# A change to a kernel

A Trainium2 kernel in raw Bass for eight cores. Each change is traced through the code before it is run; then its result is given, and at the end why.

## The reference

~~~python
import jax, jax.numpy as jnp
from jax import lax
import numpy as np
D_MODEL = 2048
BATCH = 2
SEQ = 4096
DEPTH = 1
CHUNK = 64
SGU_BLOCK = 128
D_SGU = D_MODEL // 2
SGU_HEADS = 8
SGU_HEAD_DIM = D_SGU // SGU_HEADS
D_POOL = D_MODEL // 2
POOL_WINDOWS = (2, 4, 8, 16)
POOL_GROUPS = len(POOL_WINDOWS)
POOL_GROUP_DIM = D_POOL // POOL_GROUPS
D_FF = -(-8 * D_MODEL // (3 * 256)) * 256
D_IN = 2 * D_SGU + D_POOL + 2 * D_MODEL
EPS = 1e-6
kernel_name = "hybrid_sgu_pool_gated_block"
def rms_norm(x, g):
    xf = x.astype(jnp.float32)
    y = xf * lax.rsqrt(jnp.mean(xf * xf, axis=-1, keepdims=True) + EPS)
    return (y * g.astype(jnp.float32)).astype(x.dtype)
def layer_norm(x, g, b):
    xf = x.astype(jnp.float32)
    mu = jnp.mean(xf, axis=-1, keepdims=True)
    xc = xf - mu
    y = xc * lax.rsqrt(jnp.mean(xc * xc, axis=-1, keepdims=True) + EPS)
    return (y * g.astype(jnp.float32) + b.astype(jnp.float32)).astype(x.dtype)
def sgu_mixer(u, v, ln_g, ln_b, w_s, b_s):
    bsz, s, _ = v.shape
    nb = s // SGU_BLOCK
    v = layer_norm(v, ln_g, ln_b)
    idx = jnp.arange(SGU_BLOCK)
    mask = (idx[:, None] // CHUNK) >= (idx[None, :] // CHUNK)
    w = jnp.where(mask[None], w_s, 0)
    vb = v.reshape(bsz, nb, SGU_BLOCK, SGU_HEADS, SGU_HEAD_DIM)
    mixed = jnp.einsum('hij,bnjhd->bnihd', w, vb) + b_s.T[None, None, :, :, None]
    return u * mixed.reshape(bsz, s, D_SGU)
def pool_mixer(p, w_pool, scale):
    bsz, s, _ = p.shape
    pf = p.astype(jnp.float32)
    c = jnp.cumsum(pf, axis=1)
    count = jnp.arange(1, s + 1, dtype=jnp.float32)
    means = []
    for gi, w in enumerate(POOL_WINDOWS):
        cg = c[..., gi * POOL_GROUP_DIM:(gi + 1) * POOL_GROUP_DIM]
        lag = jnp.pad(cg[:, :s - w], ((0, 0), (w, 0), (0, 0)))
        means.append((cg - lag) / jnp.minimum(count, w)[None, :, None])
    pooled = (jnp.concatenate(means, axis=-1) - pf).astype(p.dtype)
    pooled = pooled.reshape(bsz, s, POOL_GROUPS, POOL_GROUP_DIM)
    y = jnp.einsum('bsgc,gcd->bsgd', pooled, w_pool).reshape(bsz, s, D_POOL)
    return y * scale
def setup_inputs(seed: int = 0) -> dict:
    key = jax.random.key(seed)
    ks = jax.random.split(key, 20)
    f32 = jnp.float32
    def nrm(k, shape, fan_in):
        return jax.random.normal(k, shape, f32) * (fan_in ** -0.5)
    def gain(k, shape):
        return 1.0 + 0.02 * jax.random.normal(k, shape, f32)
    L = DEPTH
    return {
        "x": jax.random.normal(ks[0], (BATCH, SEQ, D_MODEL), f32),
        "norm1_pre": gain(ks[1], (L, D_MODEL)),
        "w_in": nrm(ks[2], (L, D_MODEL, D_IN), D_MODEL),
        "v_ln_g": gain(ks[3], (L, D_SGU)),
        "v_ln_b": 0.02 * jax.random.normal(ks[4], (L, D_SGU), f32),
        "sgu_w": nrm(ks[5], (L, SGU_HEADS, SGU_BLOCK, SGU_BLOCK), SGU_BLOCK),
        "sgu_b": gain(ks[6], (L, SGU_HEADS, SGU_BLOCK)),
        "pool_w": nrm(ks[7], (L, POOL_GROUPS, POOL_GROUP_DIM, POOL_GROUP_DIM), POOL_GROUP_DIM),
        "pool_scale": gain(ks[8], (L, D_POOL)),
        "w_a_out": nrm(ks[9], (L, D_SGU, D_MODEL), D_SGU),
        "w_b_out": nrm(ks[10], (L, D_POOL, D_MODEL), D_POOL),
        "w_mix_out": nrm(ks[11], (L, D_MODEL, D_MODEL), D_MODEL),
        "norm1_post": gain(ks[12], (L, D_MODEL)),
        "norm2_pre": gain(ks[13], (L, D_MODEL)),
        "w_ffn_gate": nrm(ks[14], (L, D_MODEL, D_FF), D_MODEL),
        "w_ffn_up": nrm(ks[15], (L, D_MODEL, D_FF), D_MODEL),
        "w_ffn_down": nrm(ks[16], (L, D_FF, D_MODEL), D_FF),
        "norm2_post": gain(ks[17], (L, D_MODEL)),
    }
def reference(x, norm1_pre, w_in, v_ln_g, v_ln_b, sgu_w, sgu_b, pool_w, pool_scale,
              w_a_out, w_b_out, w_mix_out, norm1_post, norm2_pre, w_ffn_gate,
              w_ffn_up, w_ffn_down, norm2_post):
    s1 = D_SGU
    s2 = 2 * D_SGU
    s3 = s2 + D_POOL
    s4 = s3 + D_MODEL
    for l in range(DEPTH):
        h = rms_norm(x, norm1_pre[l])
        z = jnp.einsum('bsd,de->bse', h, w_in[l])
        uv = jax.nn.gelu(z[..., :s2], approximate=False)
        u, v = uv[..., :s1], uv[..., s1:]
        p = z[..., s2:s3]
        gate_a = jax.nn.sigmoid(z[..., s3:s4])
        gate_b = jax.nn.sigmoid(z[..., s4:])
        y_a = sgu_mixer(u, v, v_ln_g[l], v_ln_b[l], sgu_w[l], sgu_b[l])
        y_b = pool_mixer(p, pool_w[l], pool_scale[l])
        merged = (gate_a * jnp.einsum('bsc,cd->bsd', y_a, w_a_out[l])
                  + gate_b * jnp.einsum('bsc,cd->bsd', y_b, w_b_out[l]))
        mix_out = jnp.einsum('bsd,de->bse', merged, w_mix_out[l])
        x = x + rms_norm(mix_out, norm1_post[l])
        h = rms_norm(x, norm2_pre[l])
        hid = (jax.nn.silu(jnp.einsum('bsd,df->bsf', h, w_ffn_gate[l]))
               * jnp.einsum('bsd,df->bsf', h, w_ffn_up[l]))
        ffn_out = jnp.einsum('bsf,fd->bsd', hid, w_ffn_down[l])
        x = x + rms_norm(ffn_out, norm2_post[l])
    return x
~~~

## The kernel

This version passes the check below. Parts that the changes do not touch are left out, as marked.

~~~python
import contextlib
import numpy as np
import ml_dtypes
import concourse.bass as bass
import concourse.mybir as mybir
from concourse.bass_utils import run_bass_kernel_spmd
F32 = mybir.dt.float32
BF16 = mybir.dt.bfloat16
U8 = mybir.dt.uint8
AF = mybir.ActivationFunctionType
ALU = mybir.AluOpType
ESZ = {F32: 4, BF16: 2, U8: 1}
D = 2048
DS = 1024
DFF = 5632
NFC = DFF // 128
EPS = 1e-6
NCORES = 8
TOK = 1024
HT = 512
HALO = 16
ARENA_BYTES = 212736
GRAN = 256
class Op:
    __slots__ = ("eng", "fn", "R", "W", "dma", "group", "deps", "signal", "sem", "sigval", "key", "after", "idx")
    def __init__(self, eng, fn, R, W, dma, group):
        self.eng, self.fn, self.R, self.W, self.dma, self.group = eng, fn, R, W, dma, group
        self.deps = []
        self.signal = False
        self.sem = None
        self.sigval = 0
        self.key = None
        self.after = []
        self.idx = -1
class Sched:
    def __init__(self, nc):
        self.nc = nc
        self.ops = []
# ... lines 39 to 54 left out
        for st, cnt in dims:
            span += (cnt - 1) * abs(st)
        lo = off * es
        hi = (off + span) * es
# ... lines 59 to 66 left out
        for st, cnt in outer:
# ... lines 68 to 79 left out
    def add(self, eng, fn, reads=(), writes=(), dma=False, group=None, after=()):
        R, W = [], []
        for x in reads:
            R.extend(self.res(x))
        for x in writes:
            W.extend(self.res(x))
        op = Op(eng, fn, R, W, dma, group)
        if dma:
            op.key = group if group is not None else ("k", eng) + tuple(W[0])
        op.after = list(after)
        op.idx = len(self.ops)
        self.ops.append(op)
        return op
# ... lines 93 to 134 left out
    def emit(self, sems_ctx):
# ... lines 136 to 152 left out
        for op in self.ops:
            if op.dma and op.group is not None:
                op.sigval = group_total[op.sem]
        semh = {}
# ... lines 157 to 160 left out
        for op in self.ops:
            per_eng.setdefault(op.eng, []).append(op)
        def run(engname, e):
            waited = {}
            for op in per_eng.get(engname, []):
                need = {}
                for d in op.deps:
                    dop = self.ops[d]
                    if need.get(dop.sem, 0) < dop.sigval:
                        need[dop.sem] = dop.sigval
                for s, v in need.items():
                    if waited.get(s, 0) < v:
                        e.wait_ge(semh[s], v)
                        waited[s] = v
                if op.fn is None:
                    continue
                ins = op.fn(e)
                if op.signal:
                    ins.then_inc(semh[op.sem], 16 if op.dma else 1)
        return run
K = 1024
def build_program():
    nc = bass.Bass("TRN2", target_bir_lowering=False)
    def din(name, shape, dt=F32):
        return nc.dram_tensor(name, list(shape), dt, kind="ExternalInput").ap()
    x_ext = din("x_ext", [TOK, D])
    w_v = din("w_v", [2, 128, 16, 512])
    w_u = din("w_u", [8, 128, 16, 128])
    xT = din("xT", [16, 128, HALO + TOK])
    w_pA = din("w_pA", [16, 128, 512])
    w_pB = din("w_pB", [4, 128, 16, 128])
    w_gab = din("w_gab", [16, 128, 48, 128])
    w_pool = din("w_pool", [128, 4, 2, 256])
    w_mix = din("w_mix", [4, 128, 16, 512])
    w_gu = din("w_gu", [NFC, 128, 32, 128])
    w_dn = din("w_dn", [4, 11, 128, 4, 512])
    sgwT_d = din("sgwT", [128, 8, 128])
    sgub_d = din("sgub", [128, 8, 128])
    gp1_d = din("gp1", [128, D])
    gp2_d = din("gp2", [128, D])
    g2_d = din("g2", [128, D])
    tab_d = din("tab", [128, 128])
    ident_d = din("ident", [128, 128], BF16)
    out_d = nc.dram_tensor("out", [TOK, D], F32, kind="ExternalOutput").ap()
    x1_d = [nc.dram_tensor(f"x1_{t}", [128, D], F32, kind="Internal").ap() for t in range(8)]
    with contextlib.ExitStack() as es:
        arena_t = es.enter_context(nc.sbuf_tensor("arena", [128, ARENA_BYTES], U8))
        psum_t = es.enter_context(nc.psum_tensor("psum", [128, 8, 512], F32))
        S = Sched(nc)
        def at(off, nbytes, dtype, pattern=None, **kw):
            off, nbytes = int(off), int(nbytes)
            assert 0 <= off and off + nbytes <= ARENA_BYTES, (off, nbytes)
            v = arena_t[:, off:off + nbytes].bitcast(dtype)
            return v.rearrange(pattern, **kw) if pattern else v
        class Region:
            def __init__(self, lo, hi):
                self.ptr, self.hi = int(lo), int(hi)
            def take(self, nbytes, dtype, pattern=None, **kw):
                off = (self.ptr + GRAN - 1) // GRAN * GRAN
                self.ptr = off + nbytes
                assert self.ptr <= self.hi, (self.ptr, self.hi)
                return at(off, nbytes, dtype, pattern, **kw)
        def PS(b):
            return psum_t[:, b, :]
        def PSB(b):
            return psum_t[:, b, :].bitcast(BF16)
        bank_ctr = [0]
        def nb():
            b = bank_ctr[0]
            bank_ctr[0] = (b + 1) % 8
            return b
# ... lines 232 to 238 left out
        S.fine = (1024, 2048)
        stat = at(1024, 1024, F32)
        stat_ctr = [0]
        def st(n):
            o = stat_ctr[0]
            stat_ctr[0] = o + n
            assert stat_ctr[0] <= 256
            return stat[:, o:o + n]
        def dma(eng, out, in_, group=None, after=()):
            return S.add(eng, lambda e, o=out, i=in_: e.dma_start(out=o, in_=i),
                         reads=[in_], writes=[out], dma=True, group=group, after=after)
        def wavefront(stages, items):
            n, m = len(items), len(stages)
            for step in range(n + m - 1):
                for j in reversed(range(m)):
                    i = step - j
                    if 0 <= i < n:
                        stages[j](items[i])
        def rstd_ops(ssq, rs, P):
            S.add("dve", lambda e: e.tensor_scalar(out=rs[0:P, :], in0=ssq[0:P, :], scalar1=1.0 / D,
                                                   scalar2=EPS, op0=ALU.mult, op1=ALU.add),
                  reads=[ssq], writes=[rs])
            S.add("act", lambda e: e.activation(out=rs[0:P, :], in_=rs[0:P, :], func=AF.Sqrt),
                  reads=[rs], writes=[rs])
            S.add("dve", lambda e: e.reciprocal(out=rs[0:P, :], in_=rs[0:P, :]), reads=[rs], writes=[rs])
        mergedT = at(2 * K, 32 * K, BF16, "p (t k n) -> p t k n", t=8, k=16)
        hT = at(98 * K, 32 * K, BF16, "p (k n) -> p k n", k=16)
        hTh = at(130 * K, 512, BF16, "p (k n) -> p k n", k=16)
        yAT = at(130 * K + 512, 16 * K, BF16, "p (k n) -> p k n", k=8)
        ybT = at(146 * K + 512, 16 * K, BF16, "p (k n) -> p k n", k=8)
        pooledT = at(34 * K, 16 * K, BF16, "p (k n) -> p k n", k=8)
        v_ln = at(50 * K, 16 * K, BF16, "p (t d) -> p t d", t=8)
        Wv = at(66 * K, 32 * K, BF16, "p (c k n) -> p c k n", c=2, k=16)
        sgwT = at(200 * K, 2 * K, BF16, "p (h i) -> p h i", h=8)
        wpool = at(202 * K, 4 * K, BF16, "p (g k n) -> p g k n", g=4, k=2)
        wmix = [at(o * K, 16 * K, BF16, "p (k n) -> p k n", k=16) for o in (34, 50, 170.5, 186.5)]
        gp1 = at(90 * K, 8 * K, F32)
        h2T = at(98 * K, 32 * K, BF16, "p (k n) -> p k n", k=16)
        hid = [at(o * K, 44 * K, BF16, "p (t f n) -> p t f n", t=4, f=NFC) for o in (34, 130)]
        gu_ring = [at((2 + 8 * i) * K, 8 * K, BF16, "p (k n) -> p k n", k=32) for i in range(4)]
        dn_ring = [at(o * K, 4 * K, BF16, "p (k n) -> p k n", k=4)
                   for o in (174, 178, 182, 186, 190, 194, 198, 78, 82, 86, 90, 94)]
        rstd_bc = at(162.5 * K, 4 * K, F32)
        def stage_A():
            L = HALO + TOK
            XS = 4352
            xs = [at(130.5 * K + i * XS, L * 4, F32) for i in range(16)]
            sq = [at(50 * K + i * XS, L * 4, F32) for i in range(2)]
            acc = at(50 * K + 2 * XS, L * 4, F32)
            pj = [at(130.5 * K + i * XS, L * 4, F32) for i in range(7)]
            wA = [at((18 + i) * K, K, BF16) for i in range(16)]
            ringA = [at((2 + 4 * i) * K, 4 * K, BF16, "p (k n) -> p k n", k=16) for i in range(4)]
            sA = at(18 * K, L * 4, F32)
            sB = at(18 * K + XS, L * 4, F32)
            R = Region(170.5 * K, 199 * K)
            vgo = R.ptr
            vg = [R.take(DS * 4, F32) for _ in range(4)]
            ug = [R.take(HT * 4, F32) for _ in range(2)]
            tmpA = [R.take(HT * 4, F32) for _ in range(2)]
            sgub = R.take(8 * 128 * 4, F32, "p (h i) -> p h i", h=8)
            t16 = R.take(HALO * 4, F32)
            rsh = R.take(HALO * 4, F32)
            diag = [at(vgo + i * 512, 512, F32) for i in range(9)]
            R = Region(206.5 * K, 207.5 * K)
            ones = R.take(512, F32)
            identf = R.take(512, F32)
            onesb = at(207.5 * K, 256, BF16)
            rcol = st(9)
            loads = []
            for kc in range(16):
                loads.append(dma("sp", xs[kc], xT[kc]))
            dma("act", tab, tab_d)
            dma("act", ident, ident_d)
            for kc in range(16):
                dma("pool", wA[kc], w_pA[kc], after=[loads[kc - 6]] if kc >= 6 else [])
            for i in range(4):
                dma("pool", ringA[i], w_pB[i], after=[loads[13 if i == 0 else 14]])
            for ct in range(2):
                dma("pool", Wv[:, ct], w_v[ct], after=[loads[15]])
            dma("pool", wpool, w_pool)
            dma("pool", sgwT, sgwT_d)
            S.add("dve", lambda e: e.memset(ones, 1.0), reads=[], writes=[ones])
            S.add("dve", lambda e: e.memset(onesb, 1.0), reads=[], writes=[onesb])
            ra = [0]
            def wtile(src):
                slot = ringA[ra[0] % 4]
                ra[0] += 1
                dma("pool", slot, src)
                return slot
            def halo_mm(bh, j, lhs):
                def mmph(e):
                    ins = None
                    for kc in range(16):
                        ins = e.matmul(PS(bh)[:, j * HALO:(j + 1) * HALO], lhsT=lhs(kc), rhs=hTh[:, kc, :],
                                       start=(kc == 0), stop=(kc == 15))
                    return ins
                return mmph
            def p_evac(c, banks, bh, j):
                p_ = pj[slot_of[c]]
                for hf in range(2):
                    dstp = p_[:, HALO + hf * HT: HALO + (hf + 1) * HT]
                    S.add("act", lambda e, b1=banks[hf], d=dstp: e.activation(out=d, in_=PS(b1), func=AF.Copy),
                          reads=[PS(banks[hf])], writes=[dstp])
                S.add("act", lambda e: e.activation(out=p_[:, 0:HALO], in_=PS(bh)[:, j * HALO:(j + 1) * HALO],
                                                    func=AF.Copy),
                      reads=[PS(bh)], writes=[p_[:, 0:HALO]])
# ... lines 345 to 397 left out
                    def mmp4(e, kc=kc, wk=wk, rhs=rhs, hf=hf):
                        ins = None
                        for j, c in enumerate((4, 5, 6, 7)):
                            ins = e.matmul(PS(banks4[c][hf]), lhsT=wk[:, j * 128:(j + 1) * 128], rhs=rhs,
                                           start=(kc == 0), stop=(kc == 15))
                        return ins
# ... lines 404 to 419 left out
            def p_half(c, hf):
                slot = ringA[c]
                b1 = nb()
                def mmp(e):
                    ins = None
                    for kc in range(16):
                        ins = e.matmul(PS(b1), lhsT=slot[:, kc, :], rhs=hT[:, kc, hf * HT:(hf + 1) * HT],
                                       start=(kc == 0), stop=(kc == 15))
                    return ins
                S.add("pe", mmp, reads=[slot, hT[:, :, hf * HT:(hf + 1) * HT]], writes=[PS(b1)])
                return b1
            def p_halo(c):
                slot = ringA[c]
                b2 = nb()
                S.add("pe", halo_mm(b2, 0, lambda kc: slot[:, kc, :]), reads=[slot, hTh], writes=[PS(b2)])
                return b2
            b00 = p_half(0, 0)
            bcol = nb()
            def mmcol(e):
                ins = None
                for t in range(9):
                    lo, n = (0, HALO) if t == 8 else (HALO + t * 128, 128)
                    ins = e.matmul(PS(bcol)[0:n, t:t + 1], lhsT=acc[:, lo:lo + n], rhs=ones[:, 0:1],
                                   start=True, stop=True)
                return ins
# ... lines 445 to 469 left out
            def mmbc(e):
                ins = None
                for t in range(8):
                    ins = e.matmul(PS(bb[t // 4])[:, (t % 4) * 128:(t % 4 + 1) * 128], lhsT=ones, rhs=diag[t],
                                   start=True, stop=True)
                return e.matmul(PS(bb[2])[:, 0:HALO], lhsT=ones[0:HALO, :], rhs=diag[8][0:HALO, 0:HALO],
                                start=True, stop=True)
# ... lines 477 to 497 left out
            pair = {}
            def v_stats(tb):
                if tb % 2 == 0:
                    pair["mv"], pair["rs"] = st(4), st(2)
# ... lines 502 to 504 left out
                    def mmv(e, ct=ct, b=b):
                        ins = None
                        for kc in range(16):
                            ins = e.matmul(PS(b), lhsT=hT[:, kc, tb * 128:(tb + 1) * 128],
                                           rhs=Wv[:, ct, kc, :], start=(kc == 0), stop=(kc == 15))
                        return ins
# ... lines 511 to 518 left out
                S.add("dve", lambda e: e.bn_aggr(out=o_, in_=bst), reads=[bst], writes=[o_])
            def v_norm(tb, mv, rs):
                S.add("dve", lambda e: e.tensor_scalar(out=rs, in0=mv[:, 1:4:2], scalar1=EPS, scalar2=None, op0=ALU.add),
                      reads=[mv], writes=[rs])
                S.add("act", lambda e: e.activation(out=rs, in_=rs, func=AF.Sqrt), reads=[rs], writes=[rs])
                S.add("dve", lambda e: e.reciprocal(out=rs, in_=rs), reads=[rs], writes=[rs])
                for t in (tb, tb + 1):
                    S.add("dve", lambda e, t=t: e.tensor_scalar(
                        out=v_ln[:, t, :], in0=vg[t % 4], scalar1=mv[:, 2 * (t - tb):2 * (t - tb) + 1],
                        scalar2=rs[:, t - tb:t - tb + 1], op0=ALU.subtract, op1=ALU.mult),
                        reads=[vg[t % 4], mv, rs], writes=[v_ln[:, t, :]])
# ... lines 530 to 551 left out
            v_norm(*prev)
            def u_mm(h, hf, slot):
                b1 = nb()
                def mmu(e):
                    ins = None
                    for kc in range(16):
                        ins = e.matmul(PS(b1), lhsT=slot[:, kc, :], rhs=hT[:, kc, hf * HT:(hf + 1) * HT],
                                       start=(kc == 0), stop=(kc == 15))
                    return ins
# ... lines 561 to 568 left out
                def mmx(e):
                    ins = None
                    for t in range(4):
                        ins = e.matmul(PS(b2)[:, t * 128:(t + 1) * 128],
                                       lhsT=v_ln[:, hf * 4 + t, h * 128:(h + 1) * 128], rhs=sgwT[:, h, :],
                                       start=True, stop=True)
                    return ins
# ... lines 576 to 602 left out
                    def mmb(e, m=m, g=g, b=b, hf=hf):
                        ins = None
                        for kc in range(2):
                            ins = e.matmul(PS(b), lhsT=wpool[:, g, kc, (m % 2) * 128:(m % 2 + 1) * 128],
                                           rhs=pooledT[:, 2 * g + kc, hf * HT:(hf + 1) * HT],
                                           start=(kc == 0), stop=(kc == 1))
                        return ins
# ... lines 610 to 620 left out
        def stage_B():
            sa = [at((166.5 + 2 * i) * K, HT * 4, F32) for i in range(2)]
            sb = [at((202.5 + 2 * i) * K, HT * 4, F32) for i in range(2)]
            units = [at((66 + 4 * i) * K, 4 * K, BF16, "p (k n) -> p k n", k=16) for i in range(6)]
            for d in range(16):
                w3 = [units[(3 * d + j) % 6] for j in range(3)]
                for j in range(3):
                    dma("pool", w3[j], w_gab[d][:, 16 * j:16 * (j + 1), :])
                if d in (2, 4, 6, 8):
                    dma("pool", wmix[d // 2 - 1], w_mix[d // 2 - 1])
                if d == 10:
                    dma("sp", gp1, gp1_d)
                for hf in range(2):
                    tk = slice(hf * HT, (hf + 1) * HT)
                    bs = [hf * 4 + i for i in range(4)]
                    srcs = [(0, 0, hT, 16), (1, 0, hT, 16), (2, 0, yAT, 8), (2, 8, ybT, 8)]
                    for (j, k0, act_, nk), b in zip(srcs, bs):
                        def mmg(e, w=w3[j], k0=k0, a=act_, nk=nk, b=b, tk=tk):
                            ins = None
                            for kc in range(nk):
                                ins = e.matmul(PS(b), lhsT=w[:, k0 + kc, :], rhs=a[:, kc, tk],
                                               start=(kc == 0), stop=(kc == nk - 1))
                            return ins
                        S.add("pe", mmg, reads=[w3[j], act_[:, :, tk]], writes=[PS(b)])
                    saj, sbj = sa[hf], sb[hf]
                    rb = rstd_bc[:, tk]
                    for b, o in ((bs[0], saj), (bs[1], sbj)):
                        S.add("dve", lambda e, b=b, o=o, rb=rb: e.tensor_tensor(out=o, in0=PS(b), in1=rb, op=ALU.mult),
                              reads=[PS(b), rb], writes=[o])
                        S.add("act", lambda e, o=o: e.activation(out=o, in_=o, func=AF.Sigmoid),
                              reads=[o], writes=[o])
                    S.add("dve", lambda e, b=bs[2], o=saj: e.tensor_tensor(out=o, in0=o, in1=PS(b), op=ALU.mult),
                          reads=[saj, PS(bs[2])], writes=[saj])
                    S.add("dve", lambda e, b=bs[3], o=sbj: e.tensor_tensor(out=o, in0=o, in1=PS(b), op=ALU.mult),
                          reads=[sbj, PS(bs[3])], writes=[sbj])
                    dstm = mergedT[:, hf * 4:(hf + 1) * 4, d, :]
                    S.add("dve", lambda e, a=saj, bb=sbj, dd=dstm: e.tensor_tensor(
                        out=dd, in0=a.rearrange("p (t n) -> p t n", t=4), in1=bb.rearrange("p (t n) -> p t n", t=4),
                        op=ALU.add),
                        reads=[saj, sbj], writes=[dstm])
        def stage_CD():
            xr = [at((130 + 8 * i) * K, 8 * K, F32) for i in range(3)]
            xnb = [at((154 + 4 * i) * K, 4 * K, BF16) for i in range(3)]
            mo = [at((66 + 8 * i) * K, 8 * K, F32) for i in range(3)]
            sg = [at((203 + 2 * i) * K, 2 * K, F32) for i in range(2)]
            items = [dict(tb=t, xs=xr[t % 3], xb=xnb[t % 3], mo=mo[(t + 1) % 3], parts=st(4),
                          ssq=st(1), rs=st(1), ssq2=st(1), rs2=st(1)) for t in range(8)]
            def x_load(t):
                if t < 8:
                    dma("sp", items[t]["xs"], x_ext[t * 128:(t + 1) * 128, :])
            g2r = [at(o * K, 4 * K, F32) for o in (166, 202.5)]
            x_load(0)
            for i in range(2):
                dma("sp", g2r[i], g2_d[:, i * 1024:(i + 1) * 1024])
            x_load(1)
            x_load(2)
            def c_mix(it):
                t = it["tb"]
                for et in range(4):
                    b = nb()
                    def mmc(e, b=b, et=et):
                        ins = None
                        for kc in range(16):
                            ins = e.matmul(PS(b), lhsT=mergedT[:, t, kc, :], rhs=wmix[et][:, kc, :],
                                           start=(kc == 0), stop=(kc == 15))
                        return ins
                    S.add("pe", mmc, reads=[wmix[et], mergedT[:, t]], writes=[PS(b)])
                    cols = slice(et * 512, (et + 1) * 512)
                    junk = it["xb"][:, cols]
                    part = it["parts"][:, et:et + 1]
                    S.add("act", lambda e, b=b, j=junk, p=part: e.activation(out=j, in_=PS(b), func=AF.Square,
                                                                             accum_out=p),
                          reads=[PS(b)], writes=[junk, part])
                    S.add("dve", lambda e, b=b, d=it["mo"][:, cols], g=gp1[:, cols]: e.tensor_tensor(
                        out=d, in0=PS(b), in1=g, op=ALU.mult),
                        reads=[PS(b), gp1[:, cols]], writes=[it["mo"][:, cols]])
            def c_chain(it):
                t = it["tb"]
                S.add("dve", lambda e: e.tensor_reduce(out=it["ssq"], in_=it["parts"],
                                                       axis=mybir.AxisListType.X, op=ALU.add),
                      reads=[it["parts"]], writes=[it["ssq"]])
                rstd_ops(it["ssq"], it["rs"], 128)
                S.add("dve", lambda e: e.scalar_tensor_tensor(out=it["xs"], in0=it["mo"], scalar=it["rs"],
                                                              in1=it["xs"], op0=ALU.mult, op1=ALU.add),
                      reads=[it["mo"], it["rs"], it["xs"]], writes=[it["xs"]])
                S.add("act", lambda e: e.activation(out=it["xb"], in_=it["xs"], func=AF.Square,
                                                    accum_out=it["ssq2"]),
                      reads=[it["xs"]], writes=[it["xb"], it["ssq2"]])
                dma("sp", x1_d[t], it["xs"])
                rstd_ops(it["ssq2"], it["rs2"], 128)
                for i in range(2):
                    c_ = slice(i * 1024, (i + 1) * 1024)
                    S.add("dve", lambda e, i=i, c_=c_: e.scalar_tensor_tensor(
                        out=it["xb"][:, c_], in0=it["xs"][:, c_], scalar=it["rs2"], in1=g2r[i],
                        op0=ALU.mult, op1=ALU.mult),
                        reads=[it["xs"][:, c_], it["rs2"], g2r[i]], writes=[it["xb"][:, c_]])
                dstT = h2T[:, :, t * 128:(t + 1) * 128]
                S.add("sp", lambda e: e.dma_start(out=dstT, in_=it["xb"], transpose=True),
                      reads=[it["xb"]], writes=[dstT], dma=True)
                x_load(t + 3)
            def gu_load(f):
                if f < NFC:
                    dma("pool", gu_ring[f % 4], w_gu[f])
            def d_mm(f, hf):
                slot = gu_ring[f % 4]
                b1, b2 = nb(), nb()
                tk = slice(hf * HT, (hf + 1) * HT)
                for b, k0 in ((b1, 0), (b2, 16)):
                    def mmd(e, b=b, k0=k0):
                        ins = None
                        for kc in range(16):
                            ins = e.matmul(PS(b), lhsT=slot[:, k0 + kc, :], rhs=h2T[:, kc, tk],
                                           start=(kc == 0), stop=(kc == 15))
                        return ins
                    S.add("pe", mmd, reads=[slot, h2T[:, :, tk]], writes=[PS(b)])
                sgj = sg[hf]
                S.add("act", lambda e: e.activation(out=sgj, in_=PS(b1), func=AF.Silu),
                      reads=[PS(b1)], writes=[sgj])
                dst = hid[hf][:, :, f, :]
                S.add("dve", lambda e: e.tensor_tensor(out=dst, in0=sgj.rearrange("p (t n) -> p t n", t=4),
                                                       in1=PS(b2).rearrange("p (t n) -> p t n", t=4), op=ALU.mult),
                      reads=[sgj, PS(b2)], writes=[dst])
            for t in range(8):
                c_mix(items[t])
                c_chain(items[t])
            for f in range(4):
                gu_load(f)
            d_mm(0, 0)
            d_mm(1, 0)
            d_mm(2, 0)
            d_mm(3, 0)
            for f in range(4):
                d_mm(f, 1)
                gu_load(f + 4)
            dn = 0
            for f in range(4, NFC):
                d_mm(f, 0)
                d_mm(f, 1)
                gu_load(f + 4)
                if f >= 20 and dn < 12:
                    dn_load(dn)
                    dn += 1
        def dn_load(i):
            if i < 44:
                dma("pool", dn_ring[i % 12], w_dn[i // 11, i % 11])
        def stage_E():
            fo = [at((2 + 6 * t) * K if t < 4 else (98 + 6 * (t - 4)) * K, 6 * K, F32) for t in range(8)]
            gp2 = at(122 * K, 8 * K, F32)
            f3 = [at((203 + 2 * i) * K, 2 * K, F32) for i in range(2)]
            junk = at(202 * K, K, BF16)
            x1 = [at(26 * K, 8 * K, F32)]
            x1 += [at((34 + 11 * t) * K if t < 4 else (130 + 11 * (t - 4)) * K, 8 * K, F32) for t in range(7)]
            parts = [st(4) for _ in range(7)] + [st(5)]
            dma("sp", gp2, gp2_d)
            dma("sp", x1[0], x1_d[0])
            def e_pass(et, tbs, release):
                banks = {t: nb() for t in tbs}
                for fg in range(11):
                    slot = dn_ring[(et * 11 + fg) % 12]
                    def mme(e, slot=slot, fg=fg):
                        ins = None
                        for fl in range(4):
                            fc = fg * 4 + fl
                            for t in tbs:
                                ins = e.matmul(PS(banks[t]), lhsT=hid[t // 4][:, t % 4, fc, :], rhs=slot[:, fl, :],
                                               start=(fc == 0), stop=(fc == NFC - 1))
                        return ins
                    S.add("pe", mme, reads=[slot] + [hid[t // 4][:, t % 4, fg * 4:(fg + 1) * 4, :] for t in tbs],
                          writes=[PS(banks[t]) for t in tbs])
                    if release:
                        dn_load(et * 11 + fg + 12)
                for t in tbs:
                    b = banks[t]
                    g_ = gp2[:, et * 512:(et + 1) * 512]
                    part = parts[t][:, et:et + 1]
                    dst = fo[t][:, et * 512:(et + 1) * 512] if et < 3 else f3[t % 2]
                    S.add("act", lambda e, b=b, p=part: e.activation(out=junk, in_=PS(b), func=AF.Square,
                                                                     accum_out=p),
                          reads=[PS(b)], writes=[junk, part])
                    S.add("dve", lambda e, b=b, d=dst, g_=g_: e.tensor_tensor(out=d, in0=PS(b), in1=g_, op=ALU.mult),
                          reads=[PS(b), g_], writes=[dst])
            def e_out(t):
                ssq, rs = st(1), st(1)
                S.add("dve", lambda e: e.tensor_reduce(out=ssq, in_=parts[t], axis=mybir.AxisListType.X, op=ALU.add),
                      reads=[parts[t]], writes=[ssq])
                rstd_ops(ssq, rs, 128)
                for s_, lo, hi in ((fo[t], 0, 1536), (f3[t % 2], 1536, 2048)):
                    x_ = x1[t][:, lo:hi]
                    S.add("dve", lambda e, s_=s_, x_=x_: e.scalar_tensor_tensor(out=x_, in0=s_, scalar=rs, in1=x_,
                                                                              op0=ALU.mult, op1=ALU.add),
                          reads=[s_, rs, x_], writes=[x_])
                S.add("sp", lambda e: e.dma_start(out=out_d[t * 128:(t + 1) * 128, :], in_=x1[t]),
                      reads=[x1[t]], writes=[("dram", "out", t)], dma=True)
            def e_last():
                t = 7
                halves = [nb(), nb()]
                for hc, b in enumerate(halves):
                    lo = 256 * hc
                    ps = PS(b)[:, 0:256]
                    for fg in range(11):
                        slot = dn_ring[(33 + fg) % 12]
                        def mme(e, slot=slot, fg=fg, lo=lo, ps=ps):
                            ins = None
                            for fl in range(4):
                                fc = fg * 4 + fl
                                ins = e.matmul(ps, lhsT=hid[1][:, 3, fc, :], rhs=slot[:, fl, lo:lo + 256],
                                               start=(fc == 0), stop=(fc == NFC - 1))
                            return ins
# ... lines 829 to 874 left out
        run = S.emit(lambda name: es.enter_context(nc.semaphore("s" + name)))
        with nc.Block() as block:
            @block.sync
            def _(e):
                run("sp", e)
            @block.gpsimd
            def _(e):
                run("pool", e)
            @block.tensor
            def _(e):
                run("pe", e)
            @block.scalar
            def _(e):
                run("act", e)
            @block.vector
            def _(e):
                run("dve", e)
    return nc
def _tile_cols(W, ncol):
    K, N = W.shape
    return np.ascontiguousarray(W.reshape(K // 128, 128, N // ncol, ncol).transpose(2, 1, 0, 3))
def prepare_inputs(x, norm1_pre, w_in, v_ln_g, v_ln_b, sgu_w, sgu_b, pool_w, pool_scale,
                   w_a_out, w_b_out, w_mix_out, norm1_post, norm2_pre, w_ffn_gate,
# ... lines 898 to 900 left out
    W_in = np.asarray(w_in, f32)[0]
    shared = {}
    shared["w_u"] = _tile_cols(W_in[:, 0:1024], 128)
    shared["w_v"] = _tile_cols(W_in[:, 1024:2048], 512)
    shared["w_pB"] = _tile_cols(W_in[:, 2048:2560], 128)
    shared["w_pA"] = np.ascontiguousarray(W_in[:, 2560:3072].reshape(16, 128, 512))
    ga = _tile_cols(W_in[:, 3072:5120], 128)
    gb = _tile_cols(W_in[:, 5120:7168], 128)
    wa = _tile_cols(np.asarray(w_a_out, f32)[0], 128)
    wb = _tile_cols(np.asarray(w_b_out, f32)[0], 128)
    shared["w_gab"] = np.ascontiguousarray(np.concatenate([ga, gb, wa, wb], axis=2))
    pw = np.asarray(pool_w, f32)[0]
    shared["w_pool"] = np.ascontiguousarray(pw.reshape(4, 2, 128, 256).transpose(2, 0, 1, 3))
    shared["w_mix"] = _tile_cols(np.asarray(w_mix_out, f32)[0], 512)
    wg = _tile_cols(np.asarray(w_ffn_gate, f32)[0], 128)
    wu = _tile_cols(np.asarray(w_ffn_up, f32)[0], 128)
    shared["w_gu"] = np.ascontiguousarray(np.concatenate([wg, wu], axis=2))
    wd = np.asarray(w_ffn_down, f32)[0]
    shared["w_dn"] = np.ascontiguousarray(wd.reshape(11, 4, 128, 4, 512).transpose(3, 0, 2, 1, 4))
    sw = np.asarray(sgu_w, f32)[0]
    shared["sgwT"] = np.ascontiguousarray(sw.transpose(2, 0, 1))
    shared["sgub"] = np.ascontiguousarray(np.broadcast_to(np.asarray(sgu_b, f32)[0][None], (128, 8, 128)))
    shared["gp1"] = np.ascontiguousarray(np.broadcast_to(np.asarray(norm1_post, f32)[0][None], (128, D)))
    shared["g2"] = np.ascontiguousarray(np.broadcast_to(np.asarray(norm2_pre, f32)[0][None], (128, D)))
    shared["gp2"] = np.ascontiguousarray(np.broadcast_to(np.asarray(norm2_post, f32)[0][None], (128, D)))
    tab = np.zeros((128, 128), f32)
    tab[:, 0:16] = np.asarray(norm1_pre, f32)[0].reshape(16, 128).T
    tab[:, 32:40] = np.asarray(pool_scale, f32)[0].reshape(8, 128).T
    tab[:, 40:48] = np.asarray(v_ln_g, f32)[0].reshape(8, 128).T
    tab[:, 48:56] = np.asarray(v_ln_b, f32)[0].reshape(8, 128).T
    shared["ident"] = np.eye(128, dtype=f32).astype(ml_dtypes.bfloat16)
    inv_std = np.zeros((4, 16), f32)
    inv_first = np.zeros((4, 16), f32)
# ... lines 934 to 938 left out
    S = x.shape[1]
    cores_per_b = S // TOK
    for c in range(NCORES):
# ... lines 942 to 945 left out
        if q > 0:
            xe[:HALO] = x[b, t0 - HALO:t0]
        m = dict(shared)
        m["x_ext"] = np.ascontiguousarray(x[b, t0:t0 + TOK])
        m["xT"] = np.ascontiguousarray(xe.T.reshape(16, 128, HALO + TOK))
        iv = inv_first if q == 0 else inv_std
        m["tab"] = tab.copy()
        m["tab"][:, 64:128] = iv.reshape(1, 64)
        in_maps.append(m)
    return in_maps
_CACHE = {}
def kernel(**inputs):
    in_maps = prepare_inputs(**inputs)
    if "nc" not in _CACHE:
        _CACHE["nc"] = build_program()
    nc = _CACHE["nc"]
    res = run_bass_kernel_spmd(nc, in_maps, core_ids=list(range(NCORES)))
    x = inputs["x"]
    B, S, _ = x.shape
# ... lines 965 to 971 left out
~~~

## The check

Each version is built for the chip and then run in the instruction-level simulator with its race detector on. The run must end, and the outputs must be finite and agree with the reference within bounds. A version can fail by a data race, a semaphore race, a deadlock, NaN or inf, wrong values, a read of memory that it has not written, or a refusal by the build. The simulator fills memory that was never written with NaN and refuses most reads of bytes that still belong to an earlier tile.

## Change 1, to the kernel above

~~~diff
--- before.py
+++ after.py
@@ -192,7 +192,8 @@
     w_gab = din("w_gab", [16, 128, 48, 128])
     w_pool = din("w_pool", [128, 4, 2, 256])
     w_mix = din("w_mix", [4, 128, 16, 512])
-    w_gu = din("w_gu", [NFC, 128, 32, 128])
+    w_gp = din("w_gp", [(NFC - 2) // 2, 2, 128, 2, 2, 1024])
+    w_gc = din("w_gc", [2, 128, 32, 128])
     w_dn = din("w_dn", [4, 11, 128, 4, 512])
     sgwT_d = din("sgwT", [128, 8, 128])
     sgub_d = din("sgub", [128, 8, 128])
@@ -273,11 +274,18 @@
         wpool = at(202 * K, 4 * K, BF16, "p (g k n) -> p g k n", g=4, k=2)
         wmix = [at(o * K, 16 * K, BF16, "p (k n) -> p k n", k=16) for o in (34, 50, 170.5, 186.5)]
         gp1 = at(90 * K, 8 * K, F32)
-        h2T = at(98 * K, 32 * K, BF16, "p (k n) -> p k n", k=16)
+        h2q = [[at((98 + 16 * kh + 8 * th) * K, 8 * K, BF16, "p (k n) -> p k n", k=8) for th in range(2)]
+               for kh in range(2)]
         hid = [at(o * K, 44 * K, BF16, "p (t f n) -> p t f n", t=4, f=NFC) for o in (34, 130)]
-        gu_ring = [at((2 + 8 * i) * K, 8 * K, BF16, "p (k n) -> p k n", k=32) for i in range(4)]
+        clw = [at((2 + 8 * i) * K, 8 * K, BF16, "p (k n) -> p k n", k=32) for i in range(2)]
+        raw = [at(o * K, 8 * K, BF16, "p (f h m) -> p f h m", f=2, h=2) for o in (82, 26, 18)]
+        wS52 = [at(o * K, 4 * K, BF16, "p (f m) -> p f m", f=2) for o in (90, 198)]
+        wS1 = [at(o * K, 2 * K, BF16) for o in (94, 202)]
+        wS6 = [at(o * K, 2 * K, BF16) for o in (96, 204)]
+        wS7 = [at(o * K, 2 * K, BF16) for o in (78, 80)]
+        hs = [at((174 + 8 * i) * K, 8 * K, BF16, "p (k n) -> p k n", k=8) for i in range(3)]
         dn_ring = [at(o * K, 4 * K, BF16, "p (k n) -> p k n", k=4)
-                   for o in (174, 178, 182, 186, 190, 194, 198, 78, 82, 86, 90, 94)]
+                   for o in (82, 86, 26, 30, 90, 94, 78, 174, 178, 182, 186, 190)]
         rstd_bc = at(162.5 * K, 4 * K, F32)
         def stage_A():
             L = HALO + TOK
@@ -660,15 +668,15 @@
                         reads=[saj, sbj], writes=[dstm])
         def stage_CD():
             xr = [at((130 + 8 * i) * K, 8 * K, F32) for i in range(3)]
-            xnb = [at((154 + 4 * i) * K, 4 * K, BF16) for i in range(3)]
-            mo = [at((66 + 8 * i) * K, 8 * K, F32) for i in range(3)]
-            sg = [at((203 + 2 * i) * K, 2 * K, F32) for i in range(2)]
-            items = [dict(tb=t, xs=xr[t % 3], xb=xnb[t % 3], mo=mo[(t + 1) % 3], parts=st(4),
+            xnb = [at((154 + 4 * i) * K, 4 * K, BF16) for i in range(2)]
+            mo = [at((66 + 8 * i) * K, 8 * K, F32) for i in range(2)]
+            sg = [at((69 + 2 * i) * K, 2 * K, F32) for i in range(2)]
+            items = [dict(tb=t, xs=xr[t % 3], xb=xnb[t % 2], mo=mo[t % 2], parts=st(4),
                           ssq=st(1), rs=st(1), ssq2=st(1), rs2=st(1)) for t in range(8)]
             def x_load(t):
                 if t < 8:
                     dma("sp", items[t]["xs"], x_ext[t * 128:(t + 1) * 128, :])
-            g2r = [at(o * K, 4 * K, F32) for o in (166, 202.5)]
+            g2r = [at(o * K, 4 * K, F32) for o in (162, 166)]
             x_load(0)
             for i in range(2):
                 dma("sp", g2r[i], g2_d[:, i * 1024:(i + 1) * 1024])
@@ -714,52 +722,168 @@
                         out=it["xb"][:, c_], in0=it["xs"][:, c_], scalar=it["rs2"], in1=g2r[i],
                         op0=ALU.mult, op1=ALU.mult),
                         reads=[it["xs"][:, c_], it["rs2"], g2r[i]], writes=[it["xb"][:, c_]])
-                dstT = h2T[:, :, t * 128:(t + 1) * 128]
-                S.add("sp", lambda e: e.dma_start(out=dstT, in_=it["xb"], transpose=True),
-                      reads=[it["xb"]], writes=[dstT], dma=True)
+                for kh in range(2):
+                    dstT = h2q[kh][t // 4][:, :, (t % 4) * 128:(t % 4 + 1) * 128]
+                    src = it["xb"][:, kh * 1024:(kh + 1) * 1024]
+                    S.add("sp", lambda e, d=dstT, s_=src: e.dma_start(out=d, in_=s_, transpose=True),
+                          reads=[src], writes=[dstT], dma=True)
                 x_load(t + 3)
-            def gu_load(f):
-                if f < NFC:
-                    dma("pool", gu_ring[f % 4], w_gu[f])
-            def d_mm(f, hf):
-                slot = gu_ring[f % 4]
-                b1, b2 = nb(), nb()
-                tk = slice(hf * HT, (hf + 1) * HT)
+            NP = (NFC - 2) // 2
+            NM = 2 * NP
+            def raw_load(j):
+                if j < NM:
+                    S.add("pool", lambda e: e.dma_start(out=raw[j % 3], in_=w_gp[j // 2, j % 2]),
+                          reads=[w_gp], writes=[raw[j % 3]], dma=True)
+            held = []
+            last_use = {b: -1 for b in range(8)}
+            tick = [0]
+            def balloc():
+                b = min((x for x in range(8) if x not in held), key=lambda x: last_use[x])
+                held.append(b)
+                return b
+            def bfree(b):
+                held.remove(b)
+                tick[0] += 1
+                last_use[b] = tick[0]
+            def product(dst, a_, b_):
+                S.add("dve", lambda e: e.tensor_tensor(out=dst, in0=a_.rearrange("p (t n) -> p t n", t=4),
+                                                       in1=b_.rearrange("p (t n) -> p t n", t=4), op=ALU.mult),
+                      reads=[a_, b_], writes=[dst])
+            def d_classic(i, hf):
+                slot = clw[i]
+                f = NFC - 2 + i
+                b1, b2 = balloc(), balloc()
                 for b, k0 in ((b1, 0), (b2, 16)):
                     def mmd(e, b=b, k0=k0):
                         ins = None
                         for kc in range(16):
-                            ins = e.matmul(PS(b), lhsT=slot[:, k0 + kc, :], rhs=h2T[:, kc, tk],
+                            ins = e.matmul(PS(b), lhsT=slot[:, k0 + kc, :], rhs=h2q[kc // 8][hf][:, kc % 8, :],
                                            start=(kc == 0), stop=(kc == 15))
                         return ins
-                    S.add("pe", mmd, reads=[slot, h2T[:, :, tk]], writes=[PS(b)])
+                    S.add("pe", mmd, reads=[slot, h2q[0][hf], h2q[1][hf]], writes=[PS(b)])
                 sgj = sg[hf]
                 S.add("act", lambda e: e.activation(out=sgj, in_=PS(b1), func=AF.Silu),
                       reads=[PS(b1)], writes=[sgj])
-                dst = hid[hf][:, :, f, :]
-                S.add("dve", lambda e: e.tensor_tensor(out=dst, in0=sgj.rearrange("p (t n) -> p t n", t=4),
-                                                       in1=PS(b2).rearrange("p (t n) -> p t n", t=4), op=ALU.mult),
-                      reads=[sgj, PS(b2)], writes=[dst])
+                product(hid[hf][:, :, f, :], sgj, PS(b2))
+                bfree(b1)
+                bfree(b2)
+            h11, h12, h21, h22 = h2q[0][0], h2q[0][1], h2q[1][0], h2q[1][1]
+            def hsum(out, a_, b_, op, c0, c1):
+                o, x_, y_ = out[:, :, c0:c1], a_[:, :, c0:c1], b_[:, :, c0:c1]
+                S.add("dve", lambda e: e.tensor_tensor(out=o, in0=x_, in1=y_, op=op), reads=[x_, y_], writes=[o])
+            def wsums(j, part):
+                if j >= NM:
+                    return
+                r, q = raw[j % 3], j % 2
+                a11, a12, a21, a22 = r[:, 0, 0], r[:, 0, 1], r[:, 1, 0], r[:, 1, 1]
+                jobs = (((wS52[q], r[:, :, 0], r[:, :, 1], ALU.add), (wS1[q], a11, a22, ALU.add)),
+                        ((wS6[q], a21, a11, ALU.subtract), (wS7[q], a12, a22, ALU.subtract)))[part]
+                for o, x_, y_, op in jobs:
+                    S.add("pool" if part else "dve", lambda e, o=o, x_=x_, y_=y_, op=op: e.tensor_tensor(out=o, in0=x_, in1=y_, op=op),
+                          reads=[x_, y_], writes=[o])
+            tmp = [[at((2 + 8 * q + 2 * i) * K, 2 * K, F32) for i in range(4)] for q in range(2)]
+            state = {}
+            def tset(j):
+                return [at((73 + 2 * j) * K, 2 * K, F32)] + tmp[j][1:] if j < 2 else tmp[j % 2]
+            def mm7(j, m, b):
+                r, q = raw[j % 3], j % 2
+                w_, x_ = {1: (wS1[q], hs[0]), 2: (wS52[q][:, 1], h11), 3: (r[:, 0, 0], hs[1]),
+                          4: (r[:, 1, 1], hs[2]), 5: (wS52[q][:, 0], h22), 6: (wS6[q], h12), 7: (wS7[q], h21)}[m]
+                def fn(e):
+                    ins = None
+                    for kc in range(8):
+                        ins = e.matmul(PS(b), lhsT=w_[:, kc * 128:(kc + 1) * 128], rhs=x_[:, kc, :],
+                                       start=(kc == 0), stop=(kc == 7))
+                    return ins
+                S.add("pe", fn, reads=[w_, x_], writes=[PS(b)])
+            def add2(out, ps, other, op):
+                S.add("dve", lambda e: e.tensor_tensor(out=out, in0=ps, in1=other, op=op),
+                      reads=[ps, other], writes=[out])
+            def copy2(out, ps):
+                S.add("act", lambda e: e.activation(out=out, in_=ps, func=AF.Copy), reads=[ps], writes=[out])
+            def outp(j, i, f_, hf):
+                q = j % 2
+                if q == 0:
+                    o = tset(j)[i]
+                    S.add("act", lambda e: e.activation(out=o, in_=o, func=AF.Silu), reads=[o], writes=[o])
+                else:
+                    product(hid[hf][:, :, 2 * (j // 2) + f_, :], tset(j - 1)[i], tset(j)[i])
+            def m_start(j):
+                s2 = tset(j)[0]
+                b2, b4 = balloc(), balloc()
+                mm7(j, 2, b2)
+                copy2(s2, PS(b2))
+                bfree(b2)
+                mm7(j, 4, b4)
+                state[j] = b4
+            def m_run(j):
+                s2, s5, t1, t2 = tset(j)
+                early = j in state
+                def prod(m):
+                    b = balloc()
+                    mm7(j, m, b)
+                    return b
+                if not early:
+                    b2 = prod(2)
+                    copy2(s2, PS(b2))
+                    bfree(b2)
+                b3 = prod(3)
+                add2(t2, PS(b3), s2, ALU.subtract)
+                if j:
+                    wsums(j + 1, 0)
+                b5 = prod(5)
+                copy2(s5, PS(b5))
+                bfree(b5)
+                b1 = prod(1)
+                add2(t1, PS(b1), s5, ALU.subtract)
+                add2(t2, PS(b1), t2, ALU.add)
+                bfree(b1)
+                add2(s5, PS(b3), s5, ALU.add)
+                bfree(b3)
+                outp(j, 1, 0, 1)
+                b4 = state[j] if early else prod(4)
+                raw_load(j + 3)
+                add2(t1, PS(b4), t1, ALU.add)
+                add2(s2, PS(b4), s2, ALU.add)
+                bfree(b4)
+                outp(j, 0, 1, 0)
+                b6 = prod(6)
+                add2(t2, PS(b6), t2, ALU.add)
+                bfree(b6)
+                outp(j, 3, 1, 1)
+                wsums(j + 1, 1)
+                b7 = prod(7)
+                add2(t1, PS(b7), t1, ALU.add)
+                bfree(b7)
+                outp(j, 2, 0, 0)
             for t in range(8):
                 c_mix(items[t])
+                if t in (1, 3):
+                    dma("pool", clw[t // 2], w_gc[t // 2])
+                if t == 3:
+                    raw_load(0)
                 c_chain(items[t])
-            for f in range(4):
-                gu_load(f)
-            d_mm(0, 0)
-            d_mm(1, 0)
-            d_mm(2, 0)
-            d_mm(3, 0)
-            for f in range(4):
-                d_mm(f, 1)
-                gu_load(f + 4)
-            dn = 0
-            for f in range(4, NFC):
-                d_mm(f, 0)
-                d_mm(f, 1)
-                gu_load(f + 4)
-                if f >= 20 and dn < 12:
-                    dn_load(dn)
-                    dn += 1
+            raw_load(1)
+            hsum(hs[2], h21, h11, ALU.subtract, 0, 512)
+            for lo, hi in ((0, 384), (384, 512)):
+                hsum(hs[0], h11, h22, ALU.add, lo, hi)
+                hsum(hs[1], h12, h22, ALU.subtract, lo, hi)
+            d_classic(0, 0)
+            d_classic(1, 0)
+            wsums(0, 0)
+            m_start(0)
+            wsums(1, 0)
+            m_start(1)
+            d_classic(0, 1)
+            d_classic(1, 1)
+            hsum(h12, h11, h12, ALU.add, 0, 512)
+            hsum(h21, h21, h22, ALU.add, 0, 512)
+            wsums(0, 1)
+            raw_load(2)
+            for j in range(NM):
+                m_run(j)
+            for i in range(12):
+                dn_load(i)
         def dn_load(i):
             if i < 44:
                 dma("pool", dn_ring[i % 12], w_dn[i // 11, i % 11])
@@ -768,7 +892,7 @@
             gp2 = at(122 * K, 8 * K, F32)
             f3 = [at((203 + 2 * i) * K, 2 * K, F32) for i in range(2)]
             junk = at(202 * K, K, BF16)
-            x1 = [at(26 * K, 8 * K, F32)]
+            x1 = [at(194 * K, 8 * K, F32)]
             x1 += [at((34 + 11 * t) * K if t < 4 else (130 + 11 * (t - 4)) * K, 8 * K, F32) for t in range(7)]
             parts = [st(4) for _ in range(7)] + [st(5)]
             dma("sp", gp2, gp2_d)
@@ -914,7 +1038,9 @@
     shared["w_mix"] = _tile_cols(np.asarray(w_mix_out, f32)[0], 512)
     wg = _tile_cols(np.asarray(w_ffn_gate, f32)[0], 128)
     wu = _tile_cols(np.asarray(w_ffn_up, f32)[0], 128)
-    shared["w_gu"] = np.ascontiguousarray(np.concatenate([wg, wu], axis=2))
+    shared["w_gc"] = np.ascontiguousarray(np.concatenate([wg, wu], axis=2)[NFC - 2:])
+    gp = np.stack([wg[:NFC - 2], wu[:NFC - 2]], 1).reshape((NFC - 2) // 2, 2, 2, 128, 2048)
+    shared["w_gp"] = np.ascontiguousarray(gp.transpose(0, 2, 3, 1, 4)).reshape((NFC - 2) // 2, 2, 128, 2, 2, 1024)
     wd = np.asarray(w_ffn_down, f32)[0]
     shared["w_dn"] = np.ascontiguousarray(wd.reshape(11, 4, 128, 4, 512).transpose(3, 0, 2, 1, 4))
     sw = np.asarray(sgu_w, f32)[0]
~~~

### Trace

1. The hunks in the diff's order:
   - DRAM `w_gu` becomes `w_gp` [21,2,128,2,2,1024] and `w_gc` [2,128,32,128].
   - `h2T` becomes four 8K quarters `h2q`. New: `clw`, `raw`, `wS52`, `wS1`, `wS6`, `wS7`, `hs`. `dn_ring` moves.
   - `stage_CD`: `xnb` and `mo` go from three slots to two; `sg` and `g2r` move.
   - One transpose per block becomes two.
   - `d_mm` is replaced by `d_classic` and a seven-product scheme with its own bank allocator. The first 12 `dn_load` calls now follow it.
   - `x1[0]` moves to 194K.
   - The host packs `w_gc` and `w_gp`.

2. Host packing. `np.stack([wg, wu], 1)` is (42,2,128,16,128). The reshape makes it (pair, f, gate/up, 128, 2048), and the transpose (pair, gate/up, 128, f, 2048). Splitting 2048 into 2 x 1024 puts kc 0–7 in h=0. `w_gp[j // 2, j % 2]` is [128,2,2,1024], the shape of `raw` (8 KiB bf16). The fp32 to bf16 cast is issued from `pool`, the queue the Trainium skill assigns to casting DMAs. For `w_gc`, f = 42 and 43 match `f = NFC - 2 + i`.

3. Are the seven products the right ones? With a_fh the weight blocks and h_kt the activation quarters: `wS52` holds a11+a12 and a21+a22, `wS1` a11+a22, `wS6` a21−a11, `wS7` a12−a22. `hs` holds h11+h22, h12−h22, h21−h11. `mm7` pairs these as Strassen's M1 to M7, with 6 and 7 reading the overwritten `h12` = h11+h12 and `h21` = h21+h22. In `m_run`: t2 = M3−M2+M1+M6 = C22; t1 = M1−M5+M4+M7 = C11; s5 = M3+M5 = C12; s2 = M2+M4 = C21. The `outp` arguments (1,0,1), (0,1,0), (3,1,1), (2,0,0) name those blocks as (index, f, half). The algebra closes.

4. Are `h12` and `h21` overwritten too soon? `hs[1]` and `hs[2]` are built first. `d_classic(0,0)` and `(1,0)` read h11 and h21; `(0,1)` and `(1,1)` read h12 and h22. The in-place `hsum(h12, h11, h12...)` and `hsum(h21, h21, h22...)` follow all of them in the op list, and each lists its reads and writes. M2 and M5 need plain h11 and h22, which stay untouched.

5. Buffers during the c loop. `mergedT` block t is at (2+4t)K. `clw[0]` (2–10K) loads after `c_mix` of t=1, covering blocks 0 and 1; `clw[1]` (10–18K) after t=3, covering 2 and 3. `raw[0]` (82–90K) loads at t=3, where `units` are finished and `mo` now ends at 82K. `raw[1]` (26–34K, blocks 6 and 7) and `raw[2]` (18–26K, blocks 4 and 5) follow t=7. `g2r` at 162–170K starts where `xnb` ends; stage B's `rstd_bc` and `sa` there have only earlier declared readers.

6. Temporaries versus live data. `tmp[0]` (2–10K) and `tmp[1]` (10–18K) overlie `clw`. Do the early starts destroy `clw` before `d_classic(0,1)`? `m_start` writes only `tset(j)[0]`, and for j<2 that is 73K or 75K; the other temporaries are first written in `m_run`. `sg` (69–73K) and 73–77K lie within `hid[0]`, whose t=3 row starts at 67K, 256 bytes per f: these are f=8 to 39. The classic writes are f=42 and 43 (77.5–78K), and j=1 writes f=0 and 1 (67–67.5K). By j=9 (f=8) the early uses are long finished.

7. Weight-sum slots. First trips: `wsums(0,0)`, `wsums(1,0)` and `wsums(0,1)` precede the loop; `m_run(0)` skips part 0 because of `if j:` and emits `wsums(1,1)`. In `m_run(1)`, `wsums(2,0)` rewrites `wS52[0]` and `wS1[0]`, last read by M1 and M5 of j=0. Middle, j=20: `wsums(21,0)` reads `raw[0]`, loaded in `m_run(18)` by `raw_load(21)`. `raw_load(23)` reuses `raw[2]` after M3 and M4 of j=20 and after `wsums(20,1)` in `m_run(19)`. Last, j=41: `wsums(42, ...)` returns and `raw_load(44)` is skipped. No slot is read before its load.

8. Part 1 of `wsums` runs on `pool`: bf16 `tensor_tensor`, SBUF only, thus legal for an engine without PSUM. Could a later `raw_load` on that queue overwrite `raw` while the earlier Pool subtraction is reading it? Queue order alone would not settle completion. Both ops declare `raw` parts (`reads=[x_, y_]`, `writes=[raw[j % 3]]`), so the dependence is stated to the scheduler. Whether it becomes a wait is decided in `analyze` and `emit`, partly left out; nothing printed drops it. This stays a residual doubt.

9. Banks. `balloc` takes the least recently freed unheld bank. Before the loop two M4 banks are held; `m_run(0)` adds b3 and b5, then frees b5 and takes b1, so at most four are held. `d_classic` also reaches four. M1 and M3 each have two DVE readers; M2 and M5 have one ACT reader. Every `add2` has one PSUM input, and the SBUF pair in `product` starts in one quadrant. Reuse, including against `nb()` before and after, is declared through `PS(b)`.

10. Can the queues block each other? Each engine runs its ops in list order and each dependence in the list comes from an earlier op, so raw refills waiting for M4 wait backwards only. Both transposes of a block issue from `sp`, one stream, so the cross-stream corruption the Trainium skill warns of does not arise. `dstT` is [128,8,128], 256-byte runs, matching 1024 source columns.

11. Two slots of `mo` and `xnb`: t and t+2 share one, and `c_mix(t+2)` follows `c_chain(t)` in the list. `hs` (174–198K), `wS52[1]`, `wS1[1]` and `wS6[1]` (198–206K) are written after the last `wmix` read; 206K is below `ones` at 206.5K. `wS7` (78–82K) follows the last `mo[1]` read.

12. Stage E. The twelve `dn_ring` slots cover 26–34, 78–98 and 174–194K, clear of `fo` (2–26, 98–122K), `gp2` (122–130K), `x1[0]` (194–202K), `junk` and `f3`. They overwrite `raw`, the sums and `hs` only after the last `m_run`. Part of `stage_E` and `e_last` is left out; the printed indexing is still modulo 12.

13. Accuracy. Sums are rounded to bf16 before products; products and combinations stay fp32. One Strassen level costs a modest multiple of bf16 error, before a normalised residual addition. The bound is not printed.

14. No printed line leads to a failure, so the forecast is a pass. The riskiest new access is the refill of `raw` behind Pool's own reads, closed as far as shown by the declared reads and writes in `wsums` and `raw_load`; accuracy comes next.

Verdict before the run: it passes the check (chance of passing: 79 in 100).

### Result

The version passed the check. It also gave the right result on a Trainium2 chip.

## Why change 1 passed

A near version produced NaN or inf:

~~~text
NonfiniteError: arena has 33 nan elements, 0.201416015625%
~~~

From that version to this one (the hunks that bear on the fault; one other is left out):

~~~diff
--- before.py
+++ after.py
@@ -780,9 +780,11 @@
                         ((wS6[q], a21, a11, ALU.subtract), (wS7[q], a12, a22, ALU.subtract)))[part]
                 for o, x_, y_, op in jobs:
-                    S.add("dve", lambda e, o=o, x_=x_, y_=y_, op=op: e.tensor_tensor(out=o, in0=x_, in1=y_, op=op),
+                    S.add("pool" if part else "dve", lambda e, o=o, x_=x_, y_=y_, op=op: e.tensor_tensor(out=o, in0=x_, in1=y_, op=op),
                           reads=[x_, y_], writes=[o])
             tmp = [[at((2 + 8 * q + 2 * i) * K, 2 * K, F32) for i in range(4)] for q in range(2)]
             state = {}
-            def mm7(j, m, b, first):
+            def tset(j):
+                return [at((73 + 2 * j) * K, 2 * K, F32)] + tmp[j][1:] if j < 2 else tmp[j % 2]
+            def mm7(j, m, b):
                 r, q = raw[j % 3], j % 2
                 w_, x_ = {1: (wS1[q], hs[0]), 2: (wS52[q][:, 1], h11), 3: (r[:, 0, 0], hs[1]),
@@ -803,55 +805,55 @@
                 q = j % 2
                 if q == 0:
-                    o = tmp[0][i]
+                    o = tset(j)[i]
                     S.add("act", lambda e: e.activation(out=o, in_=o, func=AF.Silu), reads=[o], writes=[o])
                 else:
-                    product(hid[hf][:, :, 2 * (j // 2) + f_, :], tmp[0][i], tmp[1][i])
+                    product(hid[hf][:, :, 2 * (j // 2) + f_, :], tset(j - 1)[i], tset(j)[i])
             def m_start(j):
-                s2 = tmp[j % 2][0]
+                s2 = tset(j)[0]
                 b2, b4 = balloc(), balloc()
-                mm7(j, 2, b2, True)
+                mm7(j, 2, b2)
                 copy2(s2, PS(b2))
                 bfree(b2)
-                mm7(j, 4, b4, True)
+                mm7(j, 4, b4)
                 state[j] = b4
             def m_run(j):
-                s2, s5, t1, t2 = tmp[j % 2]
+                s2, s5, t1, t2 = tset(j)
                 early = j in state
+                def prod(m):
+                    b = balloc()
+                    mm7(j, m, b)
+                    return b
                 if not early:
-                    b2 = balloc()
-                    mm7(j, 2, b2, True)
+                    b2 = prod(2)
                     copy2(s2, PS(b2))
                     bfree(b2)
-                b3 = balloc()
-                mm7(j, 3, b3, True)
+                b3 = prod(3)
                 add2(t2, PS(b3), s2, ALU.subtract)
                 if j:
                     wsums(j + 1, 0)
-                b5 = balloc()
-                mm7(j, 5, b5, True)
+                b5 = prod(5)
                 copy2(s5, PS(b5))
                 bfree(b5)
-                b1 = balloc()
-                mm7(j, 1, b1, True)
+                b1 = prod(1)
                 add2(t1, PS(b1), s5, ALU.subtract)
-                if early:
-                    b4 = state[j]
-                else:
-                    b4 = balloc()
-                    mm7(j, 4, b4, True)
-                raw_load(j + 3)
-                add2(s2, PS(b4), s2, ALU.add)
+                add2(t2, PS(b1), t2, ALU.add)
+                bfree(b1)
                 add2(s5, PS(b3), s5, ALU.add)
                 bfree(b3)
+                outp(j, 1, 0, 1)
+                b4 = state[j] if early else prod(4)
+                raw_load(j + 3)
+                add2(t1, PS(b4), t1, ALU.add)
+                add2(s2, PS(b4), s2, ALU.add)
+                bfree(b4)
                 outp(j, 0, 1, 0)
-                outp(j, 1, 0, 1)
-                mm7(j, 6, b1, False)
-                add2(t2, PS(b1), t2, ALU.add)
-                bfree(b1)
+                b6 = prod(6)
+                add2(t2, PS(b6), t2, ALU.add)
+                bfree(b6)
                 outp(j, 3, 1, 1)
                 wsums(j + 1, 1)
-                mm7(j, 7, b4, False)
-                add2(t1, PS(b4), t1, ALU.add)
-                bfree(b4)
+                b7 = prod(7)
+                add2(t1, PS(b7), t1, ALU.add)
+                bfree(b7)
                 outp(j, 2, 0, 0)
             for t in range(8):
~~~

The weak point is two buffers sharing bytes. `tmp[0]` covers 2–10K and `tmp[1]` 10–18K, where `clw[0]` and `clw[1]` lie, and `m_start(0)` and `m_start(1)` run before `d_classic(0, 1)` and `d_classic(1, 1)` read those weights. The line that keeps it right is in `tset`: `return [at((73 + 2 * j) * K, 2 * K, F32)] + tmp[j][1:] if j < 2`. The early M2 copies go to 73K and 75K, and the rest of `tmp` is first written in `m_run`, after both classic chunks.

The near version had `s2 = tmp[j % 2][0]`, so fp32 products landed on 2–4K and 10–12K. Declared accesses order such writes; they do not keep the weights alive.

The message fits: 33 at 0.201416015625% means 16384 elements, one 128 by 128 weight tile. Fp32 bytes read as bf16 make half the elements low halves with roughly random bits; about one in 256 has an all-ones exponent, so about 32 are expected. The likely reader is the first gate matmul of `d_classic(0, 1)`; the message does not name it. The deciding rule comes from the code: a slot must keep its bytes until its last read. The accumulating `mm7` and the engine of `wsums` also differ but do not explain this tile; neither was run alone.

The trace in hindsight. The forecast was right. Step 6 decided it: it asked "Do the early starts destroy `clw` before `d_classic(0,1)`?" and closed the question with `tset(j)[0]` at 73K and 75K, the very lines in which the near version differs. The pass, in the simulator and on the chip, settles the doubt of step 8 about Pool reads before a `raw` refill (it rested on the left-out parts of `analyze` and `emit`), that of step 12 on the unseen parts of `stage_E` and `e_last`, and that of step 13, where the bound was not printed, for the inputs of this check.

To carry over. When work is moved earlier and its scratch overlies weights, list every reader of those weights that still comes later in the op list, and check the address that each early write really uses.
